# A change to a kernel

A Trainium2 kernel in Tile for eight cores. Each change is traced through the code before it is run; then its result is given, and at the end why.

## The inputs

From the reference program:

~~~python
D_MODEL = 1024
BATCH = 1
SEQ = 256
DEPTH = 1
DEC_BATCH = 1
DEC_SEQ = 1024
PAST_LEN = 128
SSD_D_INNER = 1024
SSD_HEAD_DIM = 64
SSD_N_HEADS = SSD_D_INNER // SSD_HEAD_DIM
SSD_N_GROUPS = 2
SSD_D_STATE = 64
SSD_CONV = 5
SSD_CHUNK = 128
SSD_CONV_DIM = SSD_D_INNER + 2 * SSD_N_GROUPS * SSD_D_STATE
ATTN_HEADS = 8
ATTN_HEAD_DIM = 64
ATTN_V_DIM = 2 * ATTN_HEAD_DIM
ATTN_QK_WIDTH = ATTN_HEADS * 2 * ATTN_HEAD_DIM
ATTN_V_WIDTH = ATTN_HEADS * ATTN_V_DIM
Q_BLOCK = 128
REL_BUCKETS = 32
REL_MAX_DIST = 128
PEER_N_KEYS = 128
PEER_N_EXPERTS = PEER_N_KEYS * PEER_N_KEYS
PEER_HEADS = 8
PEER_D_KEY = 128
PEER_TOPK = 16
PEER_TOKEN_BLOCK = 128
IN_WIDTH = SSD_D_INNER + SSD_CONV_DIM + 2 * SSD_N_HEADS + 2 * ATTN_QK_WIDTH + ATTN_V_WIDTH + 2 * D_MODEL
EPS = 1e-6
kernel_name = "hybrid_ssd_diffattn_peer_encoder"
~~~

The reference program's inputs, by name, type and shape, before any split over the cores:

~~~text
x_prompt: bfloat16 [1, 256, 1024]
x_sample: bfloat16 [1, 1024, 1024]
rel_bias: bfloat16 [32, 8]
norm1_gain: bfloat16 [1, 1024]
w_in: bfloat16 [1, 1024, 7456]
conv_w: bfloat16 [1, 5, 1, 1280]
conv_b: bfloat16 [1, 1280]
dt_bias_f: bfloat16 [1, 16]
dt_bias_b: bfloat16 [1, 16]
a_log_f: bfloat16 [1, 16]
a_log_b: bfloat16 [1, 16]
d_skip: bfloat16 [1, 16]
ssd_norm_gain: bfloat16 [1, 1024]
w_ssd_proj: bfloat16 [1, 1024, 1024]
q_norm_gain: bfloat16 [1, 64]
k_norm_gain: bfloat16 [1, 64]
lambda_q1: bfloat16 [1, 64]
lambda_k1: bfloat16 [1, 64]
lambda_q2: bfloat16 [1, 64]
lambda_k2: bfloat16 [1, 64]
subln_gain: bfloat16 [1, 128]
w_attn_proj: bfloat16 [1, 1024, 1024]
w_out: bfloat16 [1, 1024, 1024]
norm2_gain: bfloat16 [1, 1024]
peer_w_q: bfloat16 [1, 1024, 1024]
peer_sub_keys: bfloat16 [1, 2, 128, 64]
peer_u: bfloat16 [1, 16384, 1024]
peer_v: bfloat16 [1, 16384, 1024]
~~~

## The kernel

This version passes the check below. Parts that the changes do not touch are left out, as marked.

~~~python
import numpy as np
import ml_dtypes
import concourse.bass as bass
import concourse.tile as tile
from concourse import mybir
BF = mybir.dt.bfloat16
F32 = mybir.dt.float32
U32 = mybir.dt.uint32
AL = mybir.AluOpType
AF = mybir.ActivationFunctionType
AX = mybir.AxisListType
ALL8 = [list(range(8))]
ALLAX = ("core_a", "core_b", "hbm")
DBG = None
EPS = 1e-6
def input_shard_spec():
    return {
        "rel_bias": (None, ALLAX),
        "dt_bias_f": (None, ALLAX),
        "dt_bias_b": (None, ALLAX),
        "a_log_f": (None, ALLAX),
        "a_log_b": (None, ALLAX),
        "d_skip": (None, ALLAX),
        "peer_u": (None, ALLAX, None),
        "peer_v": (None, ALLAX, None),
    }
def _consts():
    i = np.arange(128)
    r, c = i[:, None], i[None, :]
    parts = {}
    parts["ident"] = (r == c)
    parts["incf"] = (r <= c)
    parts["incb"] = (r >= c)
    parts["stf"] = (r > c)
    parts["stb"] = (r < c)
    parts["blk"] = ((r // 64) == (c // 64)) / 64.0
    parts["o128"] = np.full((128, 128), 1 / 128.0)
    parts["o512"] = np.full((128, 128), 1 / 512.0)
    parts["o1024"] = np.full((128, 128), 1 / 1024.0)
    parts["ones"] = np.ones((128, 128))
    parts["iota"] = np.broadcast_to(c, (128, 128))
    parts["iota16"] = np.broadcast_to(np.tile(np.arange(16), 16)[None, :], (128, 256))
    parts["hmask"] = ((r // 16) == (np.arange(128)[None, :] // 16))
    parts["tsel"] = ((r % 16) == np.arange(16)[None, :])
    off, o, arrs = {}, 0, []
    for k, a in parts.items():
        a = np.asarray(a, np.float32)
        off[k] = (o, a.shape[1])
        o += a.shape[1]
        arrs.append(a)
    return np.concatenate(arrs, 1).astype(ml_dtypes.bfloat16), off
def _buckets():
    x = np.arange(2048) - 1023
    n = np.abs(x)
    starts = [12, 16, 23, 32, 46, 64, 91]
    b = np.where(n < 8, n, 8 + sum((n >= s).astype(int) for s in starts))
    b = b + np.where(x > 0, 16, 0)
    return (np.arange(32)[:, None] == b[None, :]).astype(ml_dtypes.bfloat16)
def _flags():
    p = np.arange(128)[:, None]
    owner = np.concatenate([np.broadcast_to(np.arange(8)[None], (128, 8)), 4 * np.arange(2)[None] + p // 32], 1)
    return (np.arange(8)[:, None, None] == owner[None]).astype(np.float32)
def kernel(tc, ins, outs):
    nc = tc.nc
    V, S, P, G, Y = nc.vector, nc.scalar, nc.tensor, nc.gpsimd, nc.sync
    pid = nc.partition_id()
    pid = pid if not hasattr(pid, "snap") else pid
    cnp, coff = _consts()
    cdram = nc.inline_tensor(cnp, name="consts")
    bdram = nc.inline_tensor(_buckets(), name="buckets")
    fdram = nc.inline_tensor(_flags(), name="flags")
    const = tc.alloc_tile_pool(name="const", bufs=1)
    psum = tc.alloc_tile_pool(name="psum", bufs=4, space=bass.MemoryType.PSUM)
    dram = tc.alloc_tile_pool(name="dram", bufs=1, space=bass.MemoryType.DRAM)
    def ps(shape, dt=F32, tag="mm", bufs=4):
        return psum.tile(shape, dt, tag=tag, bufs=bufs, name=tag)
    def dump(name, ap, shape, dt):
        if DBG is not None:
            d = DBG(name, shape, dt)
            Y.dma_start(d[tuple(slice(None) for _ in shape)], ap)
    ct = const.tile([128, cnp.shape[1]], BF, name="ct")
    Y.dma_start(ct[:], cdram[:, :])
    def C(k, n=None):
        o, w = coff[k]
        return ct[:, o:o + (n or w)]
    ident = C("ident")
    flags = const.tile([128, 10], F32, name="flags")
    Y.dma_start(flags[:], fdram[bass.ds(pid, 1), :, :].rearrange("o p t -> p (o t)"))
    def col(name, ap_dram, n, dt=BF):
        t = const.tile([128, n], dt, name=name)
        Y.dma_start(t[:], ap_dram)
        return t
# ... lines 93 to 95 left out
    def tofloat(name, t, n):
        f = const.tile([128, n], F32, name=name)
        V.tensor_copy(f[:], t[:])
        return f
# ... lines 100 to 102 left out
    epst = const.tile([128, 1], F32, name="epst")
    V.memset(epst[:], EPS)
    def rsq(out, src):
        S.activation(out, src, AF.Ln, bias=epst[:])
        S.activation(out, out, AF.Exp, scale=-0.5)
    def half2(name, d):
        t = const.tile([128, 1], BF, name=name + "b")
        for m in range(2):
            Y.dma_start(t[m * 64:(m + 1) * 64, :], d[0, :].rearrange("(p o) -> p o", o=1))
        return tofloat(name, t, 1)
# ... lines 113 to 117 left out
    par = const.tile([128, 12], BF, name="par")
    for j, nme in enumerate(["dt_bias_f", "dt_bias_b", "a_log_f", "a_log_b"]):
        Y.dma_start(par[:, 2 * j:2 * j + 2], ins[nme][0:1, :].partition_broadcast(128) if False else ins[nme][0:1, :].broadcast_to([128, 2]))
    parf = const.tile([128, 8], F32, name="parf")
    V.tensor_copy(parf[:], par[:, 0:8])
    aneg = const.tile([128, 4], F32, name="aneg")
    S.activation(aneg[:], parf[:, 4:8], AF.Exp)
    V.tensor_scalar(aneg[:], aneg[:], -1.0, None, op0=AL.mult)
    dsk = const.tile([128, 1], BF, name="dsk")
# ... lines 127 to 129 left out
    cw = const.tile([128, 15], BF, name="cw")
    cb = const.tile([128, 3], BF, name="cb")
    grp = pid // 4
    cvw = ins["conv_w"][0, :, 0, :]
    cvb = ins["conv_b"][0, :]
    def lin(ap):
        return ap.rearrange("(p o) -> p o", o=1)
    with nc.allow_non_contiguous_dma("small params"):
# ... lines 138 to 146 left out
    lamt = const.tile([128, 4, 64], BF, name="lamt")
    for j, nme in enumerate(["lambda_q1", "lambda_k1", "lambda_q2", "lambda_k2"]):
        Y.dma_start(lamt[:, j, :], ins[nme][0:1, :].broadcast_to([128, 64]))
    lprod = const.tile([128, 2, 64], F32, name="lprod")
    lamf = const.tile([128, 2], F32, name="lamf")
    for j in range(2):
        V.tensor_tensor(lprod[:, j, :], lamt[:, 2 * j, :], lamt[:, 2 * j + 1, :], op=AL.mult)
    V.tensor_reduce(lamf[:], lprod[:], axis=AX.X, op=AL.add)
    S.activation(lamf[:], lamf[:], AF.Exp)
    nlam = const.tile([128, 1], F32, name="nlam")
    V.tensor_tensor(nlam[:], lamf[:, 1:2], lamf[:, 0:1], op=AL.subtract)
    V.tensor_scalar(nlam[:], nlam[:], -0.2, None, op0=AL.add)
    wk = tc.alloc_tile_pool(name="wk", bufs=2)
    ph1 = tc.alloc_tile_pool(name="ph1", bufs=1)
    uTp = tc.alloc_tile_pool(name="uTp", bufs=1, side="right")
    uT = uTp.tile([128, 8, 2048], BF, name="uT")
    ph1a = tc.alloc_tile_pool(name="ph1a", bufs=1, side="right")
    st1 = ph1a
    w_in = ins["w_in"][0]
    wz = ph1a.tile([128, 8, 128], BF, name="wz")
    wx = ph1a.tile([128, 8, 128], BF, name="wx")
    wB = ph1a.tile([128, 8, 128], BF, name="wB")
    wC = ph1a.tile([128, 8, 128], BF, name="wC")
    wq = ph1a.tile([128, 8, 128], BF, name="wq")
    wkk = ph1a.tile([128, 8, 128], BF, name="wkk")
    wv = ph1a.tile([128, 8, 132], BF, name="wv")
    def wsl(o, n):
        return w_in[:, bass.ds(o, n)].rearrange("(k p) c -> p k c", p=128)
    xnT = ph1a.tile([128, 8, 1280], BF, name="xnT")
    def norm_tile(src, n):
        xt = st1.tile([128, 1024], BF, tag="xt", name="xt", bufs=3)
        Y.dma_start(xt[:n, :], src)
        sq = st1.tile([128, 1024], BF, tag="sq", name="sq", bufs=2)
        ss = st1.tile([128, 1], F32, tag="ss", name="ss", bufs=3)
        S.activation(sq[:n, :], xt[:n, :], AF.Square, accum_out=ss[:n, :])
        rs = st1.tile([128, 1], F32, tag="rs", name="rs", bufs=3)
        S.activation(rs[:n, :], ss[:n, :], AF.Ln, bias=epst[:n, :], scale=1.0 / 1024)
        S.activation(rs[:n, :], rs[:n, :], AF.Exp, scale=-0.5)
        xs = st1.tile([128, 1024], BF, tag="xs", name="xs", bufs=3)
        V.tensor_scalar(xs[:n, :], xt[:n, :], rs[:n, :], None, op0=AL.mult)
        return xt, xs
    def transp(src, n):
        pt = ps([128, 8, 128], BF)
        for k in range(8):
            P.transpose(pt[:, k, :n], src[:n, k * 128:(k + 1) * 128], ident[:n, :n])
        return pt
    xp, xsam = ins["x_prompt"][0], ins["x_sample"][0]
    for i in range(10):
        src = xp[i * 128:(i + 1) * 128, :] if i < 2 else xsam[(i - 2) * 128:(i - 1) * 128, :]
        _, xs = norm_tile(src, 128)
        pt = transp(xs, 128)
# ... lines 198 to 212 left out
    xoT = const.tile([128, 8, 160], BF, name="xoT")
    xnoT = const.tile([128, 8, 160], BF, name="xnoT")
    for o, n, src in ((0, 128, xsam[bass.ds(pid * 128, 128), :]), (128, 32, xp[bass.ds(pid * 32, 32), :])):
        xt, xs = norm_tile(src, n)
        pt = transp(xt, n)
        S.copy(xoT[:, :, o:o + n], pt[:, :, :n])
        pt = transp(xs, n)
# ... lines 220 to 222 left out
    bo = ph1a.tile([32, 2048], BF, name="bo")
    Y.dma_start(bo[:], bdram[:, :])
    tb = ph1.tile([32, 1], BF, name="tb")
    Y.dma_start(tb[:], ins["rel_bias"][:, 0:1])
    b1 = ph1a.tile([128, 2048], BF, name="b1")
# ... lines 228 to 231 left out
    bd = dram.tile([129 * 2048], BF, name="bd")
    Y.dma_start(bd[0:128 * 2048].rearrange("(p l) -> p l", l=2048), b1[:])
    Bm = ph1.tile([128, 1920], BF, name="Bm")
    Y.dma_start(Bm[:], bd[127:127 + 128 * 2047].rearrange("(p l) -> p l", l=2047)[:, 0:1920])
    dump("Bm", Bm[:], [128, 1920], BF)
    CH = [(0, 256), (256, 512), (768, 512)]
    PADO = lambda t: t + 2 if t < 256 else t + 6
    cdiag = ph1a.tile([128, 15, 128], BF, name="cdiag")
# ... lines 240 to 242 left out
    for j, w in enumerate((wx, wB, wC)):
        raw = ph1a.tile([128, 1288], BF, name="raw%d" % j)
        for a, b in ((0, 2), (258, 262), (1286, 1288)):
            V.memset(raw[:, a:b], 0.0)
        for t0, n in CH:
# ... lines 248 to 252 left out
        cv = ph1.tile([128, 1280], BF, name="cv%d" % j)
        for t0, n in CH:
# ... lines 255 to 261 left out
    zs = ph1.tile([128, 1280], BF, name="zs")
    for t0, n in CH:
# ... lines 264 to 268 left out
    for j, (w, gn) in enumerate(((wq, qg), (wkk, kg))):
        t = ph1.tile([128, 1280], BF, name="qk%d" % j)
        for t0, n in CH:
# ... lines 272 to 274 left out
            sq = wk.tile([128, 512], BF, tag="sqk", name="sqk")
# ... lines 276 to 278 left out
            rs = wk.tile([128, 512], F32, tag="rsk", name="rsk", bufs=1)
# ... lines 280 to 283 left out
    vt = ph1.tile([128, 10, 128], BF, name="vt")
    dtr = ph1.tile([128, 10, 4], F32, name="dtr")
# ... lines 286 to 291 left out
    dts = ph1.tile([128, 10, 4], F32, name="dts")
    S.activation(dts[:], dtr[:], AF.Softplus)
    av = ph1.tile([128, 10, 4], BF, name="av")
    af = ph1.tile([128, 10, 4], F32, name="af")
# ... lines 296 to 307 left out
    projp = tc.alloc_tile_pool(name="proj", bufs=1, side="right")
    ssdp = tc.alloc_tile_pool(name="ssd", bufs=1, side="right")
    send1 = projp.tile([128, 8, 2, 160], BF, name="send1")
    rec1 = projp.tile([128, 8, 2, 160], BF, name="rec1")
    def send_view(which, i):
        if i >= 2:
            return send1[:, i - 2, which, 0:128]
        return send1[:, 4 * i:4 * i + 4, which, 128:160]
    def as_out(ap, i):
        return ap if i >= 2 else ap.rearrange("p (g t) -> p g t", g=4)
    pd = ps([128, 40])
    P.matmul(pd[:, 0:20], C("stf"), av[:, :, 0:2], start=True, stop=True)
    P.matmul(pd[:, 20:40], C("stb"), av[:, :, 2:4], start=True, stop=True)
    wst = ph1.tile([128, 10, 4], F32, name="wst")
    ed = ph1.tile([128, 2, 10, 2], F32, name="ed")
# ... lines 323 to 328 left out
    dec = ph1.tile([128, 10, 2], F32, name="dec")
    S.activation(dec[:], pd2[:].rearrange("p (c h) -> p c h", c=10), AF.Exp)
    Mt = ssdp.tile([128, 10, 4, 128], BF, name="Mt")
    Cp = ssdp.tile([128, 10, 2, 128], BF, name="Cp")
    Xd = ssdp.tile([128, 10, 4, 64], BF, name="Xd")
    stt = ssdp.tile([128, 10, 2, 64], F32, name="stt")
    msk = ct[:, coff["incf"][0]:coff["incf"][0] + 256].rearrange("p (d l) -> p d l", d=2)
    for c in range(10):
        cs = slice(c * 128, (c + 1) * 128)
        pt = ps([128, 2, 128], BF)
        P.transpose(pt[:, 0, :], xc[:, cs], ident)
        P.transpose(pt[:, 1, :], Bc[:, cs], ident)
        XB = wk.tile([128, 2, 128], BF, tag="XB", name="XB")
# ... lines 342 to 344 left out
        cbm = wk.tile([128, 2, 128], BF, tag="cbm", name="cbm")
        V.tensor_tensor(cbm[:], pcb[:].unsqueeze(1).to_broadcast([128, 2, 128]), msk, op=AL.mult)
        pseg = ps([128, 4, 128])
        for q in range(4):
            lm = wk.tile([128, 128], BF, tag="lm", name="lm", bufs=4)
            V.tensor_scalar(lm[:], C("stf" if q < 2 else "stb"), af[:, c, q:q + 1], None, op0=AL.mult)
            P.matmul(pseg[:, q, :], lm[:], C("incf" if q < 2 else "incb"), start=True, stop=True)
        E = wk.tile([128, 4, 128], BF, tag="E", name="E")
# ... lines 353 to 355 left out
        X = XB[:, 0, :].rearrange("p (h q) -> p h q", h=2).unsqueeze(1).to_broadcast([128, 2, 2, 64])
        V.tensor_tensor(Xd[:, c].rearrange("p (d h) q -> p d h q", d=2), X,
                        dts[:, c].rearrange("p (d h) -> p d h", d=2).unsqueeze(3).to_broadcast([128, 2, 2, 64]), op=AL.mult)
        Xw = wk.tile([128, 4, 64], BF, tag="Xw", name="Xw")
# ... lines 360 to 371 left out
        Ee = wk.tile([128, 2, 128], BF, tag="Ee", name="Ee")
        S.activation(Ee[:], pe[:], AF.Exp)
        V.tensor_tensor(Cp[:, c], Ee[:], Cc[:, cs].unsqueeze(1).to_broadcast([128, 2, 128]), op=AL.mult)
    prev = ssdp.tile([128, 10, 2, 64], F32, name="prev")
    prevb = ssdp.tile([128, 10, 2, 64], BF, name="prevb")
    for d, lo in ((0, 0), (1, 64)):
        hp = slice(lo, lo + 64)
        for c0, c1 in ((0, 2), (2, 10)):
# ... lines 380 to 386 left out
    for c in range(10):
        cs = slice(c * 128, (c + 1) * 128)
        py = ps([128, 128])
# ... lines 390 to 394 left out
        ysum = wk.tile([128, 128], F32, tag="ysum", name="ysum")
        V.scalar_tensor_tensor(ysum[:], xc[:, cs], dskf[:], py[:], op0=AL.mult, op1=AL.add)
        V.tensor_tensor(send_view(0, c), as_out(ysum[:], c), as_out(zs[:, cs], c), op=AL.mult)
    for i in range(10):
# ... lines 399 to 402 left out
        for m in range(2):
            mp = slice(m * 64, m * 64 + 64)
            p = ps([128, 1024], tag="big", bufs=2)
# ... lines 406 to 408 left out
            sf = wk.tile([128, 1024], F32, tag="sf", name="sf")
            mx = wk.tile([128, 1], F32, tag="mx", name="mx", bufs=4)
# ... lines 411 to 413 left out
            pt_ = wk.tile([128, 1024], BF, tag="P%d" % m, name="Pm")
            sm = wk.tile([128, 1], F32, tag="sm", name="sm", bufs=4)
            S.activation(pt_[:, :n_k], sf[:, :n_k], AF.Exp, bias=mx[:], accum_out=sm[:])
            r = wk.tile([128, 1], F32, tag="r", name="r", bufs=4)
            V.reciprocal(r[:], sm[:])
            d_ = wk.tile([128, 128], BF, tag="dg%d" % m, name="dg")
# ... lines 420 to 425 left out
        wT = wk.tile([128, 8, 128], BF, tag="wT", name="wT")
# ... lines 427 to 437 left out
        sq = wk.tile([128, 128], BF, tag="sqo", name="sqo")
        S.activation(sq[:], po[:], AF.Square)
        p2 = ps([128, 128])
        P.matmul(p2[:], C("o128"), sq[:], start=True, stop=True)
        rs = wk.tile([128, 128], F32, tag="rso", name="rso")
        rsq(rs[:], p2[:])
        V.scalar_tensor_tensor(send_view(1, i), as_out(po[:], i), slg[:], as_out(rs[:], i), op0=AL.mult, op1=AL.mult)
    dump("send1", send1[:], [128, 8, 2, 160], BF)
    u = ins["peer_u"][0]
    for e in range(16):
        ut = wk.tile([128, 1024], BF, tag="ut", name="ut")
        Y.dma_start(ut[:], u[e * 128:(e + 1) * 128, :])
        pt = transp(ut, 128)
        (V.tensor_copy if e % 2 else S.copy)(uT[:, :, e * 128:(e + 1) * 128], pt[:])
    th = projp.tile([128, 16, 160], BF, name="th")
    for j in range(8):
        wg = projp.tile([128, 8, 256], BF, tag="wg", name="wg", bufs=2)
# ... lines 455 to 459 left out
        S.activation(th[:, 2 * j:2 * j + 2, :], p[:], AF.Tanh, scale=0.5)
    pw = []
    for nme in ("w_ssd_proj", "w_attn_proj", "w_out", "peer_w_q"):
        if len(pw) == 3:
            break
        t = projp.tile([128, 8, 1024], BF, tag="pw", name="pw", bufs=3)
        if True:
            Y.dma_start(t[:], ins[nme][0].rearrange("(k p) c -> p k c", p=128))
        pw.append(t)
    ws, wa, wo = pw[:3]
    skn = projp.tile([128, 2, 64], BF, name="skn")
    Y.dma_start(skn[:], ins["peer_sub_keys"][0].rearrange("m k d -> k m d"))
    pt = ps([128, 128], BF)
    P.transpose(pt[:], skn[:].rearrange("p m d -> p (m d)"), ident)
    skT = projp.tile([128, 128], BF, name="skT")
    S.copy(skT[:], pt[:])
    ssdp.release()
    from concourse.kernels.custom_comms.mesh import tile_mesh_alltoall_device, tile_mesh_allgather_device
    tile_mesh_alltoall_device(tc, rec1[:].rearrange("p s w t -> p s (w t)"), send1[:].rearrange("p s w t -> p s (w t)"),
                              replica_groups=ALL8)
    ph1.release()
    wk.release()
    big = tc.alloc_tile_pool(name="big", bufs=1)
    pc = tc.alloc_tile_pool(name="pc", bufs=1)
    wk = tc.alloc_tile_pool(name="wkB", bufs=2)
    yn = pc.tile([128, 8, 160], BF, name="yn")
    rsg = pc.tile([128, 2, 160], F32, name="rsg")
    sqy = pc.tile([128, 8, 160], BF, name="sqy")
# ... lines 488 to 495 left out
    mix = pc.tile([128, 8, 160], BF, name="mix")
    for j in range(0, 8, 2):
        p1 = ps([128, 2, 160])
        p2 = ps([128, 2, 160])
# ... lines 500 to 505 left out
        m1 = wk.tile([128, 2, 160], F32, tag="m1", name="m1")
        m2 = wk.tile([128, 2, 160], F32, tag="m2", name="m2")
# ... lines 508 to 510 left out
    hT = pc.tile([128, 8, 160], F32, name="hT")
    sqh = pc.tile([128, 8, 160], BF, name="sqh")
    for j in range(0, 8, 2):
        p1 = ps([128, 2, 160])
# ... lines 515 to 523 left out
    rsh = pc.tile([128, 160], F32, name="rsh")
    rsq(rsh[:], ph[:])
    x2T = big.tile([128, 8, 160], BF, name="x2T")
    for j in range(8):
        V.scalar_tensor_tensor(x2T[:, j, :], hT[:, j, :], g2f[:, j:j + 1], rsh[:], op0=AL.mult, op1=AL.mult)
    hb = pc.tile([128, 8, 160], BF, name="hb")
    S.copy(hb[:], hT[:])
    dump("hT", hT[:], [128, 8, 160], F32)
    dump("x2T", x2T[:], [128, 8, 160], BF)
    x2a = big.tile([128, 8, 8, 160], BF, name="x2a")
    tile_mesh_allgather_device(tc, x2a[:].rearrange("p r k t -> p r (k t)"), x2T[:].rearrange("p k t -> p (k t)"),
                               "R p f -> S p R f", replica_groups=ALL8)
    hbp = pc.tile([128, 8, 128], BF, name="hbp")
    S.copy(hbp[:].rearrange("p k (g t) -> p k g t", g=4), hT[:, :, 128:160].unsqueeze(2).to_broadcast([128, 8, 4, 32]))
    htok = big.tile([128, 2, 1024], BF, name="htok")
    for w in range(2):
        for hf in range(2):
            p = ps([128, 512])
            for k in range(4):
                kk = hf * 4 + k
                l = hb[:, kk, 0:128] if w == 0 else hbp[:, kk, :]
                P.matmul(p[:, k * 128:(k + 1) * 128], l, ident, start=True, stop=True)
            S.copy(htok[:, w, hf * 512:(hf + 1) * 512], p[:])
    wpq = projp.tile([128, 8, 1024], BF, tag="pw", name="pw", bufs=3)
    Y.dma_start(wpq[:], ins["peer_w_q"][0].rearrange("(k p) c -> p k c", p=128))
    pq = pc.tile([128, 10, 8, 16], BF, name="pq")
    for j in range(0, 8, 2):
        p1 = ps([128, 2, 160])
        for jj in range(2):
            cs = slice((j + jj) * 128, (j + jj + 1) * 128)
            for k in range(8):
                P.matmul(p1[:, jj, :], wpq[:, k, cs], x2T[:, k, :], start=(k == 0), stop=(k == 7))
        S.copy(pq[:, :, j:j + 2, :].rearrange("p i h t -> p h i t"), p1[:].rearrange("p h (i t) -> p h i t", i=10))
    top = pc.tile([128, 10, 2, 16], F32, name="top")
    tix = pc.tile([128, 10, 2, 16], U32, name="tix")
    best = pc.tile([128, 10, 16], F32, name="best")
    pos = pc.tile([128, 10, 16], U32, name="pos")
    def top16(vals, idxs, src, scratch):
        V.max(vals[:, 0:8], src)
        V.max_index(idxs[:, 0:8], vals[:, 0:8], src)
        V.match_replace(scratch, vals[:, 0:8], src, -3e38)
        V.max(vals[:, 8:16], scratch)
        V.max_index(idxs[:, 8:16], vals[:, 8:16], scratch)
    for i in range(10):
        if i % 4 == 0:
            ni = min(4, 10 - i)
            sc = pc.tile([128, 2, 4, 128], F32, tag="sc", name="sc", bufs=3)
            for m in range(2):
                mp = slice(m * 64, m * 64 + 64)
                p = ps([128, 4, 128])
                for q in range(ni):
                    P.matmul(p[:, q, :], pq[mp, i + q].rearrange("p h t -> p (h t)"), skT[mp, :], start=True, stop=True)
                S.copy(sc[:, m, :ni, :], p[:, :ni, :])
        for m in range(2):
            scr = wk.tile([128, 128], F32, tag="scr", name="scr")
            top16(top[:, i, m], tix[:, i, m], sc[:, m, i % 4, :], scr[:])
        cand = wk.tile([128, 16, 16], F32, tag="cand", name="cand")
        V.tensor_tensor(cand[:], top[:, i, 0, :].unsqueeze(2).to_broadcast([128, 16, 16]),
                        top[:, i, 1, :].unsqueeze(1).to_broadcast([128, 16, 16]), op=AL.add)
        scr2 = wk.tile([128, 256], F32, tag="scr2", name="scr2")
        top16(best[:, i], pos[:, i], cand[:].rearrange("p a b -> p (a b)"), scr2[:])
    gate = pc.tile([128, 10, 16], F32, name="gate")
    gsum = pc.tile([128, 10], F32, name="gsum")
    V.tensor_tensor(gate[:], best[:], best[:, :, 0:1].to_broadcast([128, 10, 16]), op=AL.subtract)
    S.activation(gate[:], gate[:], AF.Exp)
    V.tensor_reduce(gsum[:], gate[:], axis=AX.X, op=AL.add)
    V.reciprocal(gsum[:], gsum[:])
    V.tensor_tensor(gate[:], gate[:], gsum[:].unsqueeze(2).to_broadcast([128, 10, 16]), op=AL.mult)
    ab = pc.tile([128, 2, 10, 16], U32, name="ab")
    V.tensor_scalar(ab[:, 0], pos[:], 4, None, op0=AL.logical_shift_right)
    V.tensor_scalar(ab[:, 1], pos[:], 15, None, op0=AL.bitwise_and)
    abf = pc.tile([128, 2, 10, 16], BF, name="abf")
    V.tensor_copy(abf[:], ab[:])
    tixf = pc.tile([128, 10, 2, 16], BF, name="tixf")
    V.tensor_copy(tixf[:], tix[:])
    vals = pc.tile([128, 3, 10, 16], BF, name="vals")
    V.tensor_copy(vals[:, 2], gate[:])
    i16 = C("iota16").rearrange("p (a b) -> p a b", a=16)
    for i in range(10):
        for m in range(2):
            eq = wk.tile([128, 16, 16], BF, tag="eq", name="eq")
            V.tensor_tensor(eq[:], abf[:, m, i, :].unsqueeze(2).to_broadcast([128, 16, 16]), i16, op=AL.is_equal)
            V.tensor_tensor(eq[:], eq[:], tixf[:, i, m, :].unsqueeze(1).to_broadcast([128, 16, 16]), op=AL.mult)
            with nc.allow_low_precision("one nonzero term"):
                V.tensor_reduce(vals[:, m, i, :], eq[:], axis=AX.X, op=AL.add)
    hm = C("hmask").rearrange("p (h j) -> p h j", h=8)
    tkc = big.tile([128, 3, 160], F32, name="tkc")
    pk = ps([128, 3, 160])
    for i in range(10):
        for w in range(3):
            ex = wk.tile([128, 8, 16], BF, tag="ex", name="ex", bufs=4)
            V.tensor_tensor(ex[:], vals[:, w, i, :].unsqueeze(1).to_broadcast([128, 8, 16]), hm, op=AL.mult)
            P.matmul(pk[:, w, i * 16:(i + 1) * 16], ex[:].rearrange("p h j -> p (h j)"), C("tsel"), start=True, stop=True)
    V.tensor_copy(tkc[:], pk[:])
    dump("tkc", tkc[:], [128, 3, 160], F32)
    wk.release()
    pc.release()
    projp.release()
    p2b = tc.alloc_tile_pool(name="p2b", bufs=1)
    p2a = tc.alloc_tile_pool(name="p2a", bufs=1, side="right")
    wk = p2a
    Gr = p2a.tile([128, 5, 8, 16, 32], BF, name="Gr")
    vv = p2b.tile([128, 16, 1024], BF, name="vv")
    Y.dma_start(vv[:], ins["peer_v"][0].rearrange("(e p) d -> p e d", p=128))
    for q in range(5):
        Gs = p2a.tile([128, 8, 16, 32], BF, tag="Gs", name="Gs", bufs=2)
        for t0 in range(0, 32, 4):
            p = ps([128, 4, 128])
            for t in range(t0, t0 + 4):
                A = wk.tile([128, 128], BF, tag="A", name="A", bufs=4)
                B = wk.tile([128, 128], BF, tag="B", name="B", bufs=4)
                tt = q * 32 + t
                V.tensor_scalar(A[:], C("iota"), tkc[:, 0, tt:tt + 1], tkc[:, 2, tt:tt + 1], op0=AL.is_equal, op1=AL.mult)
                V.tensor_scalar(B[:], C("iota"), tkc[:, 1, tt:tt + 1], None, op0=AL.is_equal)
                P.matmul(p[:, t - t0, :], B[:], A[:], start=True, stop=True)
            S.copy(Gs[:, :, :, t0:t0 + 4], p[:].rearrange("p t (s e) -> p s e t", s=8))
        tile_mesh_alltoall_device(tc, Gr[:, q].rearrange("p s e t -> p s (e t)"), Gs[:].rearrange("p s e t -> p s (e t)"),
                                  replica_groups=ALL8)
    W = p2b.tile([128, 16, 1280], BF, name="W")
    for e in range(16):
        for c0, r0, rn, o, n in ((0, 0, 4, 0, 128), (512, 4, 4, 0, 128), (1024, 0, 8, 128, 32)):
            p = ps([128, 512])
            for k in range(8):
                P.matmul(p[:, :rn * n], uT[:, k, e * 128:(e + 1) * 128], x2a[:, r0:r0 + rn, k, o:o + n], start=(k == 0), stop=(k == 7))
            S.activation(W[:, e, c0:c0 + rn * n], p[:, :rn * n], AF.Gelu)
        w_ = W[:, e, 0:1024].rearrange("p (r q t) -> p r q t", r=8, q=4)
        V.tensor_tensor(w_, w_, Gr[:, 0:4, :, e, :].rearrange("p q r t -> p r q t"), op=AL.mult)
        w_ = W[:, e, 1024:1280].rearrange("p (r t) -> p r t", r=8)
        V.tensor_tensor(w_, w_, Gr[:, 4, :, e, :], op=AL.mult)
    p2a.release()
    uTp.release()
    p2 = tc.alloc_tile_pool(name="p2", bufs=1, side="right")
    part = p2.tile([128, 8, 10, 128], BF, name="part")
    for ti in range(10):
        p = ps([128, 1024], tag="big", bufs=2)
        for e in range(16):
            l = W[:, e, ti * 128:(ti + 1) * 128]
            for hf in range(2):
                P.matmul(p[:, hf * 512:(hf + 1) * 512], l, vv[:, e, hf * 512:(hf + 1) * 512], start=(e == 0), stop=(e == 15))
        V.scalar_tensor_tensor(part[:, :, ti, :], htok[:, 0 if ti < 8 else 1, :].rearrange("p (s c) -> p s c", s=8), flags[:, ti:ti + 1],
                               p[:].rearrange("p (s c) -> p s c", s=8), op0=AL.mult, op1=AL.add)
    recf = p2.tile([128, 8, 10, 128], BF, name="recf")
    tile_mesh_alltoall_device(tc, recf[:].rearrange("p s t c -> p s (t c)"), part[:].rearrange("p s t c -> p s (t c)"),
                              replica_groups=ALL8)
    fin = p2.tile([128, 10, 128], BF, name="fin")
    for ti in range(10):
        with nc.allow_low_precision("final rounding"):
            V.tensor_reduce(fin[:, ti, :], recf[:, :, ti, :].rearrange("p r c -> p c r"), axis=AX.X, op=AL.add)
    fall = p2.tile([128, 8, 10, 128], BF, name="fall")
    tile_mesh_allgather_device(tc, fall[:].rearrange("p r t c -> p r (t c)"), fin[:].rearrange("p t c -> p (t c)"),
                               "R p f -> S p R f", replica_groups=ALL8)
    for ti in range(10):
        dst = outs[1][0, ti * 128:(ti + 1) * 128, :] if ti < 8 else outs[0][0, (ti - 8) * 128:(ti - 7) * 128, :]
        Y.dma_start(dst.rearrange("p (r c) -> p r c", r=8), fall[:, :, ti, :])
    p2.release()
    p2b.release()
    big.release()
    dram.release()
    psum.release()
    const.release()
~~~

## The check

Each version is built for the chip and then run in the instruction-level simulator with its race detector on. The run must end, and the outputs must be finite and agree with the reference within bounds. A version can fail by a data race, a semaphore race, a deadlock, NaN or inf, wrong values, a read of memory that it has not written, or a refusal by the build. The simulator fills memory that was never written with NaN and refuses most reads of bytes that still belong to an earlier tile. Tile gives a tile its slot at its first write; tiles of one tag take their slots in the order in which the code first writes them, while other ready work may be reordered; a deadlock over slots is found when the kernel is built.

## Change 1, to the kernel above

~~~diff
--- before.py
+++ after.py
@@ -39,7 +39,7 @@
     parts["o1024"] = np.full((128, 128), 1 / 1024.0)
     parts["ones"] = np.ones((128, 128))
     parts["iota"] = np.broadcast_to(c, (128, 128))
-    parts["iota16"] = np.broadcast_to(np.tile(np.arange(16), 16)[None, :], (128, 256))
+    parts["iota16"] = np.broadcast_to(np.repeat(np.arange(16), 16)[None, :], (128, 256))
     parts["hmask"] = ((r // 16) == (np.arange(128)[None, :] // 16))
     parts["tsel"] = ((r % 16) == np.arange(16)[None, :])
     off, o, arrs = {}, 0, []
@@ -58,7 +58,8 @@
     return (np.arange(32)[:, None] == b[None, :]).astype(ml_dtypes.bfloat16)
 def _flags():
     p = np.arange(128)[:, None]
-    owner = np.concatenate([np.broadcast_to(np.arange(8)[None], (128, 8)), 4 * np.arange(2)[None] + p // 32], 1)
+    two = 2 * np.arange(4)[None] + p // 64
+    owner = np.concatenate([two, two, 4 * np.arange(2)[None] + p // 32], 1)
     return (np.arange(8)[:, None, None] == owner[None]).astype(np.float32)
 def kernel(tc, ins, outs):
     nc = tc.nc
@@ -159,7 +160,7 @@
     wk = tc.alloc_tile_pool(name="wk", bufs=2)
     ph1 = tc.alloc_tile_pool(name="ph1", bufs=1)
     uTp = tc.alloc_tile_pool(name="uTp", bufs=1, side="right")
-    uT = uTp.tile([128, 8, 2048], BF, name="uT")
+    uT = [uTp.tile([128, 8, 512], BF, tag="uT", name="uT", bufs=4) for _ in range(4)]
     ph1a = tc.alloc_tile_pool(name="ph1a", bufs=1, side="right")
     st1 = ph1a
     w_in = ins["w_in"][0]
@@ -448,7 +449,7 @@
         ut = wk.tile([128, 1024], BF, tag="ut", name="ut")
         Y.dma_start(ut[:], u[e * 128:(e + 1) * 128, :])
         pt = transp(ut, 128)
-        (V.tensor_copy if e % 2 else S.copy)(uT[:, :, e * 128:(e + 1) * 128], pt[:])
+        (V.tensor_copy if e % 2 else S.copy)(uT[e // 4][:, :, e % 4 * 128:e % 4 * 128 + 128], pt[:])
     th = projp.tile([128, 16, 160], BF, name="th")
     for j in range(8):
         wg = projp.tile([128, 8, 256], BF, tag="wg", name="wg", bufs=2)
@@ -460,8 +461,6 @@
         S.activation(th[:, 2 * j:2 * j + 2, :], p[:], AF.Tanh, scale=0.5)
     pw = []
     for nme in ("w_ssd_proj", "w_attn_proj", "w_out", "peer_w_q"):
-        if len(pw) == 3:
-            break
         t = projp.tile([128, 8, 1024], BF, tag="pw", name="pw", bufs=3)
         if True:
             Y.dma_start(t[:], ins[nme][0].rearrange("(k p) c -> p k c", p=128))
@@ -471,7 +470,7 @@
     Y.dma_start(skn[:], ins["peer_sub_keys"][0].rearrange("m k d -> k m d"))
     pt = ps([128, 128], BF)
     P.transpose(pt[:], skn[:].rearrange("p m d -> p (m d)"), ident)
-    skT = projp.tile([128, 128], BF, name="skT")
+    skT = const.tile([128, 128], BF, name="skT")
     S.copy(skT[:], pt[:])
     ssdp.release()
     from concourse.kernels.custom_comms.mesh import tile_mesh_alltoall_device, tile_mesh_allgather_device
@@ -526,157 +525,168 @@
     x2T = big.tile([128, 8, 160], BF, name="x2T")
     for j in range(8):
         V.scalar_tensor_tensor(x2T[:, j, :], hT[:, j, :], g2f[:, j:j + 1], rsh[:], op0=AL.mult, op1=AL.mult)
-    hb = pc.tile([128, 8, 160], BF, name="hb")
-    S.copy(hb[:], hT[:])
+    hbd = pc.tile([128, 3, 8, 128], BF, name="hbd")
+    for c in range(3):
+        n, o = (64, 64 * c) if c < 2 else (32, 128)
+        (S.copy if c else V.tensor_copy)(hbd[:, c].rearrange("p k (g t) -> p k g t", t=n),
+                                         hT[:, :, o:o + n].unsqueeze(2).to_broadcast([128, 8, 128 // n, n]))
     dump("hT", hT[:], [128, 8, 160], F32)
     dump("x2T", x2T[:], [128, 8, 160], BF)
     x2a = big.tile([128, 8, 8, 160], BF, name="x2a")
     tile_mesh_allgather_device(tc, x2a[:].rearrange("p r k t -> p r (k t)"), x2T[:].rearrange("p k t -> p (k t)"),
                                "R p f -> S p R f", replica_groups=ALL8)
-    hbp = pc.tile([128, 8, 128], BF, name="hbp")
-    S.copy(hbp[:].rearrange("p k (g t) -> p k g t", g=4), hT[:, :, 128:160].unsqueeze(2).to_broadcast([128, 8, 4, 32]))
-    htok = big.tile([128, 2, 1024], BF, name="htok")
-    for w in range(2):
-        for hf in range(2):
-            p = ps([128, 512])
-            for k in range(4):
-                kk = hf * 4 + k
-                l = hb[:, kk, 0:128] if w == 0 else hbp[:, kk, :]
-                P.matmul(p[:, k * 128:(k + 1) * 128], l, ident, start=True, stop=True)
-            S.copy(htok[:, w, hf * 512:(hf + 1) * 512], p[:])
-    wpq = projp.tile([128, 8, 1024], BF, tag="pw", name="pw", bufs=3)
-    Y.dma_start(wpq[:], ins["peer_w_q"][0].rearrange("(k p) c -> p k c", p=128))
-    pq = pc.tile([128, 10, 8, 16], BF, name="pq")
+    wpq = pw[3]
+    pq = big.tile([128, 10, 8, 16], BF, name="pq")
     for j in range(0, 8, 2):
         p1 = ps([128, 2, 160])
         for jj in range(2):
             cs = slice((j + jj) * 128, (j + jj + 1) * 128)
             for k in range(8):
                 P.matmul(p1[:, jj, :], wpq[:, k, cs], x2T[:, k, :], start=(k == 0), stop=(k == 7))
-        S.copy(pq[:, :, j:j + 2, :].rearrange("p i h t -> p h i t"), p1[:].rearrange("p h (i t) -> p h i t", i=10))
-    top = pc.tile([128, 10, 2, 16], F32, name="top")
-    tix = pc.tile([128, 10, 2, 16], U32, name="tix")
-    best = pc.tile([128, 10, 16], F32, name="best")
-    pos = pc.tile([128, 10, 16], U32, name="pos")
+        (S.copy if j % 4 else V.tensor_copy)(pq[:, :, j:j + 2, :].rearrange("p i h t -> p h i t"), p1[:].rearrange("p h (i t) -> p h i t", i=10))
+    htok = big.tile([128, 3, 1024], BF, name="htok")
+    for c in range(3):
+        for hf in range(2):
+            p = ps([128, 512])
+            for k in range(4):
+                P.matmul(p[:, k * 128:(k + 1) * 128], hbd[:, c, hf * 4 + k, :], ident, start=True, stop=True)
+            S.copy(htok[:, c, hf * 512:(hf + 1) * 512], p[:])
+    wk.release()
+    pc.release()
+    projp.release()
+    pr = tc.alloc_tile_pool(name="pr", bufs=1)
+    p2 = tc.alloc_tile_pool(name="p2", bufs=1, side="right")
+    W = p2.tile([128, 16, 1280], BF, name="W")
+    vv = p2.tile([128, 16, 1024], BF, name="vv")
+    Y.dma_start(vv[:], ins["peer_v"][0].rearrange("(e p) d -> p e d", p=128))
     def top16(vals, idxs, src, scratch):
         V.max(vals[:, 0:8], src)
         V.max_index(idxs[:, 0:8], vals[:, 0:8], src)
         V.match_replace(scratch, vals[:, 0:8], src, -3e38)
         V.max(vals[:, 8:16], scratch)
         V.max_index(idxs[:, 8:16], vals[:, 8:16], scratch)
-    for i in range(10):
-        if i % 4 == 0:
-            ni = min(4, 10 - i)
-            sc = pc.tile([128, 2, 4, 128], F32, tag="sc", name="sc", bufs=3)
+    hm = C("hmask").rearrange("p (h j) -> p h j", h=8)
+    i16 = C("iota16").rearrange("p (a b) -> p a b", a=16)
+    iorep = pr.tile([128, 128, 8], BF, name="iorep")
+    V.tensor_copy(iorep[:], C("iota").unsqueeze(2).to_broadcast([128, 128, 8]))
+    Gr = []
+    for q in range(5):
+        sc = pr.tile([128, 2, 2, 128], F32, tag="sc", name="sc", bufs=2)
+        for m in range(2):
+            mp = slice(m * 64, m * 64 + 64)
+            p = ps([128, 2, 128])
+            for i in range(2):
+                P.matmul(p[:, i, :], pq[mp, 2 * q + i].rearrange("p h t -> p (h t)"), skT[mp, :], start=True, stop=True)
+            S.copy(sc[:, m], p[:])
+        top = pr.tile([128, 2, 2, 16], F32, tag="top", name="top", bufs=2)
+        tix = pr.tile([128, 2, 2, 16], U32, tag="tix", name="tix", bufs=2)
+        for i in range(2):
             for m in range(2):
-                mp = slice(m * 64, m * 64 + 64)
+                scr = pr.tile([128, 128], F32, tag="scr", name="scr", bufs=1)
+                top16(top[:, i, m], tix[:, i, m], sc[:, m, i, :], scr[:])
+        cand = pr.tile([128, 2, 16, 16], F32, tag="cand", name="cand", bufs=1)
+        best = pr.tile([128, 2, 16], F32, tag="best", name="best", bufs=2)
+        pos = pr.tile([128, 2, 16], U32, tag="pos", name="pos", bufs=2)
+        for i in range(2):
+            V.tensor_tensor(cand[:, i], top[:, i, 0].unsqueeze(2).to_broadcast([128, 16, 16]),
+                            top[:, i, 1].unsqueeze(1).to_broadcast([128, 16, 16]), op=AL.add)
+            scr2 = pr.tile([128, 256], F32, tag="scr2", name="scr2", bufs=1)
+            top16(best[:, i], pos[:, i], cand[:, i].rearrange("p a b -> p (a b)"), scr2[:])
+        gate = pr.tile([128, 2, 16], F32, tag="gate", name="gate", bufs=2)
+        gsum = pr.tile([128, 2], F32, tag="gsum", name="gsum", bufs=2)
+        vals = pr.tile([128, 3, 2, 16], BF, tag="vals", name="vals", bufs=2)
+        V.tensor_tensor(gate[:], best[:], best[:, :, 0:1].to_broadcast([128, 2, 16]), op=AL.subtract)
+        S.activation(gate[:], gate[:], AF.Exp)
+        V.tensor_reduce(gsum[:], gate[:], axis=AX.X, op=AL.add)
+        V.reciprocal(gsum[:], gsum[:])
+        V.tensor_tensor(vals[:, 2], gate[:], gsum[:].unsqueeze(2).to_broadcast([128, 2, 16]), op=AL.mult)
+        ab = pr.tile([128, 2, 2, 16], U32, tag="ab", name="ab", bufs=1)
+        V.tensor_scalar(ab[:, :, 0], pos[:], 4, None, op0=AL.logical_shift_right)
+        V.tensor_scalar(ab[:, :, 1], pos[:], 15, None, op0=AL.bitwise_and)
+        abf = pr.tile([128, 4, 16], BF, tag="abf", name="abf", bufs=2)
+        V.tensor_copy(abf[:], ab[:].rearrange("p i m k -> p (i m) k"))
+        tixf = pr.tile([128, 4, 16], BF, tag="tixf", name="tixf", bufs=2)
+        V.tensor_copy(tixf[:], tix[:].rearrange("p i m k -> p (i m) k"))
+        eq = pr.tile([128, 4, 16, 16], BF, tag="eq", name="eq", bufs=1)
+        V.tensor_tensor(eq[:], abf[:].unsqueeze(2).to_broadcast([128, 4, 16, 16]),
+                        i16.unsqueeze(1).to_broadcast([128, 4, 16, 16]), op=AL.is_equal)
+        G.tensor_tensor(eq[:], eq[:], tixf[:].unsqueeze(3).to_broadcast([128, 4, 16, 16]), op=AL.mult)
+        for w in (8, 4, 2):
+            V.tensor_tensor(eq[:, :, 0:w], eq[:, :, 0:w], eq[:, :, w:2 * w], op=AL.add)
+        V.tensor_tensor(vals[:, 0:2].rearrange("p m i k -> p i m k"), eq[:, :, 0].rearrange("p (i m) k -> p i m k", m=2),
+                        eq[:, :, 1].rearrange("p (i m) k -> p i m k", m=2), op=AL.add)
+        pk = ps([128, 3, 2, 16])
+        for i in range(2):
+            ex = pr.tile([128, 3, 8, 16], BF, tag="ex", name="ex", bufs=2)
+            V.tensor_tensor(ex[:], vals[:, :, i].unsqueeze(2).to_broadcast([128, 3, 8, 16]),
+                            hm.unsqueeze(1).to_broadcast([128, 3, 8, 16]), op=AL.mult)
+            for w in range(3):
+                P.matmul(pk[:, w, i, :], ex[:, w].rearrange("p h j -> p (h j)"), C("tsel"), start=True, stop=True)
+        tk = pr.tile([128, 3, 4, 8], BF, tag="tk", name="tk", bufs=2)
+        S.copy(tk[:], pk[:].rearrange("p w i (a b) -> p w (i a) b", b=8))
+        Gs = p2.tile([128, 8, 16, 32], BF, tag="Gs", name="Gs", bufs=2)
+        for t8 in range(4):
+            A = p2.tile([128, 128, 8], BF, tag="A", name="A", bufs=2)
+            B = p2.tile([128, 128, 8], BF, tag="B", name="B", bufs=2)
+            bc = lambda w: tk[:, w, t8].unsqueeze(1).to_broadcast([128, 128, 8])
+            V.tensor_tensor(A[:], iorep[:], bc(0), op=AL.is_equal)
+            (G if t8 % 2 else V).tensor_tensor(A[:], A[:], bc(2), op=AL.mult)
+            V.tensor_tensor(B[:], iorep[:], bc(1), op=AL.is_equal)
+            for t0 in (0, 4):
                 p = ps([128, 4, 128])
-                for q in range(ni):
-                    P.matmul(p[:, q, :], pq[mp, i + q].rearrange("p h t -> p (h t)"), skT[mp, :], start=True, stop=True)
-                S.copy(sc[:, m, :ni, :], p[:, :ni, :])
-        for m in range(2):
-            scr = wk.tile([128, 128], F32, tag="scr", name="scr")
-            top16(top[:, i, m], tix[:, i, m], sc[:, m, i % 4, :], scr[:])
-        cand = wk.tile([128, 16, 16], F32, tag="cand", name="cand")
-        V.tensor_tensor(cand[:], top[:, i, 0, :].unsqueeze(2).to_broadcast([128, 16, 16]),
-                        top[:, i, 1, :].unsqueeze(1).to_broadcast([128, 16, 16]), op=AL.add)
-        scr2 = wk.tile([128, 256], F32, tag="scr2", name="scr2")
-        top16(best[:, i], pos[:, i], cand[:].rearrange("p a b -> p (a b)"), scr2[:])
-    gate = pc.tile([128, 10, 16], F32, name="gate")
-    gsum = pc.tile([128, 10], F32, name="gsum")
-    V.tensor_tensor(gate[:], best[:], best[:, :, 0:1].to_broadcast([128, 10, 16]), op=AL.subtract)
-    S.activation(gate[:], gate[:], AF.Exp)
-    V.tensor_reduce(gsum[:], gate[:], axis=AX.X, op=AL.add)
-    V.reciprocal(gsum[:], gsum[:])
-    V.tensor_tensor(gate[:], gate[:], gsum[:].unsqueeze(2).to_broadcast([128, 10, 16]), op=AL.mult)
-    ab = pc.tile([128, 2, 10, 16], U32, name="ab")
-    V.tensor_scalar(ab[:, 0], pos[:], 4, None, op0=AL.logical_shift_right)
-    V.tensor_scalar(ab[:, 1], pos[:], 15, None, op0=AL.bitwise_and)
-    abf = pc.tile([128, 2, 10, 16], BF, name="abf")
-    V.tensor_copy(abf[:], ab[:])
-    tixf = pc.tile([128, 10, 2, 16], BF, name="tixf")
-    V.tensor_copy(tixf[:], tix[:])
-    vals = pc.tile([128, 3, 10, 16], BF, name="vals")
-    V.tensor_copy(vals[:, 2], gate[:])
-    i16 = C("iota16").rearrange("p (a b) -> p a b", a=16)
-    for i in range(10):
-        for m in range(2):
-            eq = wk.tile([128, 16, 16], BF, tag="eq", name="eq")
-            V.tensor_tensor(eq[:], abf[:, m, i, :].unsqueeze(2).to_broadcast([128, 16, 16]), i16, op=AL.is_equal)
-            V.tensor_tensor(eq[:], eq[:], tixf[:, i, m, :].unsqueeze(1).to_broadcast([128, 16, 16]), op=AL.mult)
-            with nc.allow_low_precision("one nonzero term"):
-                V.tensor_reduce(vals[:, m, i, :], eq[:], axis=AX.X, op=AL.add)
-    hm = C("hmask").rearrange("p (h j) -> p h j", h=8)
-    tkc = big.tile([128, 3, 160], F32, name="tkc")
-    pk = ps([128, 3, 160])
-    for i in range(10):
-        for w in range(3):
-            ex = wk.tile([128, 8, 16], BF, tag="ex", name="ex", bufs=4)
-            V.tensor_tensor(ex[:], vals[:, w, i, :].unsqueeze(1).to_broadcast([128, 8, 16]), hm, op=AL.mult)
-            P.matmul(pk[:, w, i * 16:(i + 1) * 16], ex[:].rearrange("p h j -> p (h j)"), C("tsel"), start=True, stop=True)
-    V.tensor_copy(tkc[:], pk[:])
-    dump("tkc", tkc[:], [128, 3, 160], F32)
-    wk.release()
-    pc.release()
-    projp.release()
-    p2b = tc.alloc_tile_pool(name="p2b", bufs=1)
-    p2a = tc.alloc_tile_pool(name="p2a", bufs=1, side="right")
-    wk = p2a
-    Gr = p2a.tile([128, 5, 8, 16, 32], BF, name="Gr")
-    vv = p2b.tile([128, 16, 1024], BF, name="vv")
-    Y.dma_start(vv[:], ins["peer_v"][0].rearrange("(e p) d -> p e d", p=128))
-    for q in range(5):
-        Gs = p2a.tile([128, 8, 16, 32], BF, tag="Gs", name="Gs", bufs=2)
-        for t0 in range(0, 32, 4):
-            p = ps([128, 4, 128])
-            for t in range(t0, t0 + 4):
-                A = wk.tile([128, 128], BF, tag="A", name="A", bufs=4)
-                B = wk.tile([128, 128], BF, tag="B", name="B", bufs=4)
-                tt = q * 32 + t
-                V.tensor_scalar(A[:], C("iota"), tkc[:, 0, tt:tt + 1], tkc[:, 2, tt:tt + 1], op0=AL.is_equal, op1=AL.mult)
-                V.tensor_scalar(B[:], C("iota"), tkc[:, 1, tt:tt + 1], None, op0=AL.is_equal)
-                P.matmul(p[:, t - t0, :], B[:], A[:], start=True, stop=True)
-            S.copy(Gs[:, :, :, t0:t0 + 4], p[:].rearrange("p t (s e) -> p s e t", s=8))
-        tile_mesh_alltoall_device(tc, Gr[:, q].rearrange("p s e t -> p s (e t)"), Gs[:].rearrange("p s e t -> p s (e t)"),
+                for t in range(4):
+                    P.matmul(p[:, t, :], B[:, :, t0 + t], A[:, :, t0 + t], start=True, stop=True)
+                S.copy(Gs[:, :, :, t8 * 8 + t0:t8 * 8 + t0 + 4], p[:].rearrange("p t (s e) -> p s e t", s=8))
+        gr = p2.tile([128, 8, 16, 32], BF, tag="Gr", name="Gr", bufs=2)
+        tile_mesh_alltoall_device(tc, gr[:].rearrange("p s e t -> p s (e t)"), Gs[:].rearrange("p s e t -> p s (e t)"),
                                   replica_groups=ALL8)
-    W = p2b.tile([128, 16, 1280], BF, name="W")
-    for e in range(16):
-        for c0, r0, rn, o, n in ((0, 0, 4, 0, 128), (512, 4, 4, 0, 128), (1024, 0, 8, 128, 32)):
+        Gr.append(gr)
+    CHK = ((0, 64, 512), (64, 64, 512), (128, 32, 256))
+    for c, (o, n, w) in enumerate(CHK):
+        for e in range(16):
             p = ps([128, 512])
             for k in range(8):
-                P.matmul(p[:, :rn * n], uT[:, k, e * 128:(e + 1) * 128], x2a[:, r0:r0 + rn, k, o:o + n], start=(k == 0), stop=(k == 7))
-            S.activation(W[:, e, c0:c0 + rn * n], p[:, :rn * n], AF.Gelu)
-        w_ = W[:, e, 0:1024].rearrange("p (r q t) -> p r q t", r=8, q=4)
-        V.tensor_tensor(w_, w_, Gr[:, 0:4, :, e, :].rearrange("p q r t -> p r q t"), op=AL.mult)
-        w_ = W[:, e, 1024:1280].rearrange("p (r t) -> p r t", r=8)
-        V.tensor_tensor(w_, w_, Gr[:, 4, :, e, :], op=AL.mult)
-    p2a.release()
+                P.matmul(p[:, :w], uT[e // 4][:, k, e % 4 * 128:e % 4 * 128 + 128], x2a[:, :, k, o:o + n], start=(k == 0), stop=(k == 7))
+            S.activation(W[:, e, c * 512:c * 512 + w], p[:, :w], AF.Gelu)
+        for u in range(2 if c < 2 else 1):
+            w_ = W[:, :, c * 512:c * 512 + w].rearrange("p e (r t) -> p e r t", r=8)[:, :, :, u * 32:(u + 1) * 32]
+            V.tensor_tensor(w_, w_, Gr[2 * c + u][:].rearrange("p r e t -> p e r t"), op=AL.mult)
+    for c, (o, n, w) in enumerate(CHK):
+        nt = w // 128
+        fw = nt * 128
+        part = uTp.tile([128, 8, 512], BF, tag="uT", name="part", bufs=4)[:].rearrange("p a b -> p (a b)")
+        for ti in range(nt):
+            p = ps([128, 1024], tag="big", bufs=2)
+            for e in range(16):
+                l = W[:, e, c * 512 + ti * 128:c * 512 + (ti + 1) * 128]
+                for hf in range(2):
+                    P.matmul(p[:, hf * 512:(hf + 1) * 512], l, vv[:, e, hf * 512:(hf + 1) * 512], start=(e == 0), stop=(e == 15))
+            V.scalar_tensor_tensor(part[:, ti * 1024:(ti + 1) * 1024], htok[:, c], flags[:, 4 * c + ti:4 * c + ti + 1],
+                                   p[:], op0=AL.mult, op1=AL.add)
+        recf = uTp.tile([128, 8, 512], BF, tag="uT", name="recf", bufs=4)[:].rearrange("p a b -> p (a b)")[:, 0:8 * fw].rearrange("p (s f) -> p s f", s=8)
+        tile_mesh_alltoall_device(tc, recf, part[:, 0:8 * fw].rearrange("p (s f) -> p s f", s=8), replica_groups=ALL8)
+        fin = p2.tile([128, 512], BF, tag="fin", name="fin", bufs=2)
+        if c < 2:
+            with nc.allow_low_precision("final rounding"):
+                V.tensor_reduce(fin[:, :fw], recf.rearrange("p r f -> p f r"), axis=AX.X, op=AL.add)
+        else:
+            p = ps([128, 512])
+            for r in range(8):
+                P.matmul(p[:, :fw], ident, recf[:, r, :], start=(r == 0), stop=(r == 7))
+            V.tensor_copy(fin[:, :fw], p[:, :fw])
+        fall = uTp.tile([128, 8, 512], BF, tag="uT", name="fall", bufs=4)[:].rearrange("p a b -> p (a b)")
+        tile_mesh_allgather_device(tc, fall[:, 0:8 * fw].rearrange("p (s f) -> p s f", s=8), fin[:, :fw],
+                                   "R p f -> S p R f", replica_groups=ALL8)
+        src = fall[:, 0:8 * fw].rearrange("p (n d) -> p n d", d=1024)
+        if c < 2:
+            dst = outs[1][0].rearrange("(n h q t) d -> h q t n d", h=2, q=2, t=64)
+            for h in range(2):
+                Y.dma_start(dst[h, c], src[h * 64:(h + 1) * 64])
+        else:
+            Y.dma_start(outs[0][0].rearrange("(n p) d -> p n d", p=128), src)
+    p2.release()
     uTp.release()
-    p2 = tc.alloc_tile_pool(name="p2", bufs=1, side="right")
-    part = p2.tile([128, 8, 10, 128], BF, name="part")
-    for ti in range(10):
-        p = ps([128, 1024], tag="big", bufs=2)
-        for e in range(16):
-            l = W[:, e, ti * 128:(ti + 1) * 128]
-            for hf in range(2):
-                P.matmul(p[:, hf * 512:(hf + 1) * 512], l, vv[:, e, hf * 512:(hf + 1) * 512], start=(e == 0), stop=(e == 15))
-        V.scalar_tensor_tensor(part[:, :, ti, :], htok[:, 0 if ti < 8 else 1, :].rearrange("p (s c) -> p s c", s=8), flags[:, ti:ti + 1],
-                               p[:].rearrange("p (s c) -> p s c", s=8), op0=AL.mult, op1=AL.add)
-    recf = p2.tile([128, 8, 10, 128], BF, name="recf")
-    tile_mesh_alltoall_device(tc, recf[:].rearrange("p s t c -> p s (t c)"), part[:].rearrange("p s t c -> p s (t c)"),
-                              replica_groups=ALL8)
-    fin = p2.tile([128, 10, 128], BF, name="fin")
-    for ti in range(10):
-        with nc.allow_low_precision("final rounding"):
-            V.tensor_reduce(fin[:, ti, :], recf[:, :, ti, :].rearrange("p r c -> p c r"), axis=AX.X, op=AL.add)
-    fall = p2.tile([128, 8, 10, 128], BF, name="fall")
-    tile_mesh_allgather_device(tc, fall[:].rearrange("p r t c -> p r (t c)"), fin[:].rearrange("p t c -> p (t c)"),
-                               "R p f -> S p R f", replica_groups=ALL8)
-    for ti in range(10):
-        dst = outs[1][0, ti * 128:(ti + 1) * 128, :] if ti < 8 else outs[0][0, (ti - 8) * 128:(ti - 7) * 128, :]
-        Y.dma_start(dst.rearrange("p (r c) -> p r c", r=8), fall[:, :, ti, :])
-    p2.release()
-    p2b.release()
+    pr.release()
     big.release()
     dram.release()
     psum.release()
~~~

### Trace

1. The diff, in order.
 - `iota16`: `np.tile` becomes `np.repeat`, so `i16[p,a,b]` is a.
 - `_flags`: columns 0-7 become `two, two`; 8 and 9 stay.
 - `uT`: one tile becomes four [128,8,512] tiles of tag "uT", bufs=4; the copy index becomes `uT[e // 4]`.
 - `pw`: a fourth tile is taken on bufs=3.
 - `skT`: moves from projp to const.
 - `hb`, `hbp` become `hbd` (three chunks); `htok` grows to three.
 - Routing: moves into pools pr and p2 inside one `for q in range(5)` loop that also builds Gs and calls the all-to-all; `Gr` becomes five tiles of tag "Gr", bufs=2.
 - W: chunk-outer, with the multiplies by Gr after the q loop.
 - Tail: three chunks, `part`/`recf`/`fall` on tag "uT".

2. Routing arithmetic. `eq[p,im,a,k]` is 1 where `abf[im,k]` equals a, then times `tixf[im,a]`. Halving with w=8,4,2 leaves planes 0 and 1, and the last add writes `vals[:, 0:2]` through "p m i k -> p i m k". One nonzero term per sum, indices at most 127, exact in BF. `ab` is [i, m], as `tix` is, so the two flattenings "(i m)" agree. `tk` has token i*16+a*8+b, so t8 = 2i+a. `A[:, :, t0 + t]` gives the gated one-hot of a token, `B` the other one-hot. This closes.

3. Engines. The `G.tensor_tensor` calls read `eq`, `tixf`, `A` and `tk`, all SBUF. `tk` is filled from PSUM by `S.copy`, so GpSimd never touches PSUM, which the Trainium skill's PSUM page forbids. Tile draws the semaphores between V and G on A. Legal.

4. Chunk indices. c=0: W column ti*128+p is r*64+t, so r = 2ti + p//64, which is `two`. c=1 reads flags 4-7, c=2 reads 8 and 9 with 4ti + p//32. `htok[:, c]` at p holds token 64c + p%64 (c<2) or 128 + p%32. Output row for r=2n+h is 256n+128h+64c+t, as `dst[h, c]` has it. `part[:, 0:8*fw]` is nt*1024 wide, 4096 or 2048, split in eight. The values would be right.

5. The fourth `pw` tile. Does its DMA stall others? It needs the slot of `ws`, whose readers are the mix matmuls after the first all-to-all. None of those reads `pw[3]`; the first reader is the `pq` loop, later. The load of `skn` is ready independently and may be scheduled ahead of the blocked DMA. No cycle. `skT` is written by `S.copy` while its pool const is live, before any q reads it. Closes.

6. Space in the last phase, bytes per partition. p2: W 40960, vv 32768, Gs 16384, A 4096, B 4096, Gr 16384, fin 2048, sum 116736. uT 32768. big: 2560+20480+2560+6144 = 31744. pr: iorep 2048, sc 4096, top 512, tix 512, scr 512, cand 2048, best 256, pos 256, scr2 1024, gate 256, gsum 64, vals 384, ab 256, abf 256, tixf 256, eq 2048, ex 1536, tk 384, sum 16704. Together 197952. const: ct has 1808 columns, 3616; xoT and xnoT 5120; skT 256; lamt and lprod 1024; the rest small and partly left out. About 208000 to 209000 against about 212,800. The printed sum fits, though some const lines are unseen. PSUM: four "mm" banks plus two "big" tiles of two banks is eight.

7. Slots over the q loop. Facts: `Gs` has bufs=2, `gr` bufs=2, "mm" has bufs=4. The only readers of `gr` are `V.tensor_tensor(w_, w_, Gr[2 * c + u]...)`, after the loop.
 - q=0: Gs0 in slot 0, all-to-all writes gr0 in slot 0, Gs0 freed.
 - q=1: Gs1 in slot 1, gr1 in slot 1, Gs1 freed.
 - q=2: Gs2 in slot 0 is filled. Its all-to-all must write gr2, which needs gr0 freed, that is, the multiply c=0, u=0.
 - q=3: Gs3 in slot 1 is filled; gr3 waits for gr1, and also comes after gr2 in its tag.
 - q=4: Gs4 needs slot 0, still held by Gs2 until the all-to-all of q=2 has read it.

8. Can the multiply for c=0 run early? It reads W, columns 0 to 511, for all sixteen e. Those come from `p = ps([128, 512])`, tag "mm". Scheduling may hoist ready work, so the question is whether these p tiles can be first written before q=4 is finished. Tiles of one tag are first written in code order, and all "mm" tiles of q=4 stand earlier: two for `sc`, one for `pk`, eight for Gs.

9. q=4 by hand. The two `sc` tiles are drained to `sc`, `pk` to `tk`; those free. Then t8=0 gives p(0) and p(1), t8=1 gives p(2) and p(3): four "mm" slots. Each is drained only by `S.copy(Gs[:, :, :, ...], ...)`, the first of which must obtain Gs4's slot. It cannot. So four banks stay full and p(4), at t8=2, has no slot. A and B have bufs=2, so t8=0 and t8=1 fit and t8=2 frees nothing. The W tiles for c=0 come after p(4) to p(7), so none is written.

10. The cycle closes: W c=0 waits for "mm" slots; these wait for the copies into Gs4; Gs4 waits for Gs2; Gs2 waits for the all-to-all of q=2; that waits for gr0; gr0 waits for the multiply of W c=0. Could the "big" tag help? After the attention loop it serves only the tail's `p` of 1024, after W. Could the all-to-all free Gs2 before it owns gr2? Its body is not printed; its arguments name gr as destination and Gs as source, with no intermediate tile shown. In the version before, `Gr` was one tile holding all five q, so no such wait existed.

11. Remaining places. `part`, `recf`, `fall` take the uT slots after the last W matmul: part0, recf0, fall0, part1, then recf1 takes part0's slot once its all-to-all is done. No cycle there. `fin` for c<2 reduces under `allow_low_precision`; c=2 accumulates eight identity matmuls in one bank with one start. Fine.

12. Ranking. The indices and operands hold and the printed space fits. The slot cycle of steps 7 to 10 does not depend on a particular schedule, given first writes in code order per tag, and would be found when the kernel is built. The forecast is a deadlock over slots; the residual doubt is the all-to-all's unseen body.

Verdict before the run: it deadlocks (chance of passing: 8 in 100).

### Result

The version deadlocked.

~~~text
concourse.bass_interp.DeadlockException: Deadlock detected!
Tile Gr_3463 (needed by I-3465, InstRemoteDMABroadcastHostgenTriggerAnt from custom_comms/mesh.py::135) is waiting for a slot of tag 'Gr' (without tag= or offset=, a tile's tag is its name) of pool 'p2' (bufs=2); all of that tag's slots are held by Gr_3137, Gr_3300.
Tile Gs_3720 (needed by I-3731, InstTensorCopy from kernel.py::639) is waiting for a slot of tag 'Gs' (without tag= or offset=, a tile's tag is its name) of pool 'p2' (bufs=2); all of that tag's slots are held by Gs_3394, Gs_3557.
Tile mm_3760 (needed by I-3761, InstMatmult from kernel.py::638) is waiting for a slot of tag 'mm' (without tag= or offset=, a tile's tag is its name) of pool 'psum' (bufs=4); all of that tag's slots are held by mm_3726, mm_3732, mm_3743, mm_3749.
If the tiles on a line above must be live at the same time, raise bufs= for their tag or give some of them another tag.
Core 0, ins I-3468, InstRemoteDMABroadcastHostgenTriggerAnt from custom_comms/mesh.py::144 deadlocked waiting for instruction I-3465, InstRemoteDMABroadcastHostgenTriggerAnt from custom_comms/mesh.py::135 to complete in instruction I-3468
Core 0, ins I-3469, InstRemoteWaitInc from custom_comms/mesh.py::156 deadlocked waiting for instruction I-3468, InstRemoteDMABroadcastHostgenTriggerAnt from custom_comms/mesh.py::144 to complete in instruction I-3469
Core 0, ins I-3469, InstRemoteWaitInc from custom_comms/mesh.py::156 deadlocked waiting for instruction I-3465, InstRemoteDMABroadcastHostgenTriggerAnt from custom_comms/mesh.py::135 to start in instruction I-3469
Core 0, ins I-3628, InstRemoteDMABroadcastHostgenTriggerAnt from custom_comms/mesh.py::135 deadlocked waiting for instruction I-3465, InstRemoteDMABroadcastHostgenTriggerAnt from custom_comms/mesh.py::135 to start in instruction I-3628
[cut]
~~~

## Trying a fix

Steps 7 to 10 found it: Gr_3137 and Gr_3300 are q=0 and q=1, Gr_3463 is q=2. Gs_3394 and Gs_3557 (q=2, 3) block Gs_3720; four undrained tiles block mm_3760. The multiplies must precede q=2; five `Gr` buffers add 24576 bytes, too many for step 6.

~~~diff
--- before.py
+++ after.py
@@ -642,6 +642,9 @@
                                   replica_groups=ALL8)
         Gr.append(gr)
-    CHK = ((0, 64, 512), (64, 64, 512), (128, 32, 256))
-    for c, (o, n, w) in enumerate(CHK):
+        CHK = ((0, 64, 512), (64, 64, 512), (128, 32, 256))
+        if q in (0, 2):
+            continue
+        c = q // 2
+        o, n, w = CHK[c]
         for e in range(16):
             p = ps([128, 512])
~~~

The W work now follows q=1, 3 and 4, with c = 0, 1 and 2, so its "mm" tiles precede those of the next q. Two `gr` tiles are live at most, and each pair is read before a slot is needed again. No space is added. The loop names reused are set again before use. The remaining risk is a race or a wrong value in the routing or the tail, which the deadlock hid; steps 2 to 4 and 11 make it small. Chance of passing: 83 in 100.

The patched version passed the check.

The run confirms that order inside the loop ends the deadlock and that no race or wrong value hid behind it; it was not run on a chip. The patch cures the fault. "must precede q=2" is false: c=0 need only stand before q=4, whose copies into `Gs` block. The patch gives up freedom of order: q=2's "mm" tiles now follow W's c=0 tiles. A separate PSUM tag for W, within eight banks, is another place to mend.

## Why change 1 failed

The deciding rule is from the check's text: tiles of one tag are first written in code order. The code supplies the rest: five `gr` tiles on bufs=2, whose readers stand behind the loop and need "mm" tiles written after all those of q=4. In the first kernel one `Gr` tile held all five q, so no all-to-all waited for a multiply.

On a chip. The build stops while the instructions are being ordered, so no program exists and nothing reaches a chip.

The trace in hindsight. The forecast was right, by the real cause; steps 7 to 10 decided it. Step 9's "t8=2 frees nothing" is true, but the reason it gives, the two buffers of `A` and `B`, is not: the matmuls of t8=0 need only `A`, `B` and PSUM, so they finish and free that pair, and the message names no wait on either tag. The missing "mm" slot alone stops p(4). Step 11 is false in "take the uT slots after the last W matmul": the first slot, `uT[0]`, is last read at c=2, e=3. The space sums recount correctly. Step 10's doubt about the unprinted all-to-all body is settled: I-3465 waits for its Gr slot. Steps 5 and 6 leaned on left-out lines; the message lists no wait on "pw", and the patched version, which leaves the pools and "pw" as they were, passed.

To carry over. When a one-piece buffer becomes several tiles of one tag, count the tiles first written before the first reader of any of them; if that exceeds bufs=, follow what the blocked producer holds, including a PSUM tag that the reader's own inputs share.
